# A change to a kernel

A Trainium2 kernel in Tile. Each change is traced through the code before it is run; then its result is given, and at the end why.

## The inputs

From the reference program:

~~~python
D_MODEL = 2048
BATCH = 1
SEQ = 256
DEPTH = 1
CHUNK = 64
N_MEM = 256
HG_WIDTH = D_MODEL // 2
HG_KDIM = 128
HG_HEADS = HG_WIDTH // HG_KDIM
HG_VDIM = HG_WIDTH // HG_HEADS
LRU_WIDTH = D_MODEL // 2
LRU_BLOCKS = 8
LRU_BLOCK = LRU_WIDTH // LRU_BLOCKS
CONV_WIDTH = 4
LRU_C = 8.0
XA_HEADS = 4
XA_HEAD_DIM = D_MODEL // XA_HEADS
D_FF = 256 * ((8 * D_MODEL // 3 + 255) // 256)
N_BRANCH = 2
IN_COLS = 4 * HG_WIDTH + 2 * LRU_WIDTH + N_BRANCH * D_MODEL
EPS = 1e-6
kernel_name = 'hybrid_hgrn2_rglru_gated_merge_macaron'
~~~

The reference program's inputs, by name, type and shape:

~~~text
x: float32 [1, 256, 2048]
mem: float32 [1, 256, 2048]
ffn1_norm: float32 [1, 2048]
ffn1_w_up: float32 [1, 2048, 11264]
ffn1_w_down: float32 [1, 5632, 2048]
mix_norm: float32 [1, 2048]
w_in: float32 [1, 2048, 10240]
b_gate: float32 [1, 2, 2048]
hgrn_lb_logits: float32 [2, 1024]
hgrn_norm: float32 [1, 1024]
conv_w: float32 [1, 4, 1024]
conv_b: float32 [1, 1024]
lru_wa: float32 [1, 8, 128, 128]
lru_ba: float32 [1, 1024]
lru_wx: float32 [1, 8, 128, 128]
lru_bx: float32 [1, 1024]
lru_lambda: float32 [1, 1024]
w_branch_a: float32 [1, 1024, 2048]
w_branch_b: float32 [1, 1024, 2048]
w_out: float32 [1, 2048, 2048]
xattn_norm: float32 [1, 2048]
mem_norm: float32 [1, 2048]
xattn_wq: float32 [1, 2048, 2048]
xattn_wkv: float32 [1, 2048, 4096]
xattn_wo: float32 [1, 2048, 2048]
ffn2_norm: float32 [1, 2048]
ffn2_w_up: float32 [1, 2048, 11264]
ffn2_w_down: float32 [1, 5632, 2048]
final_norm: float32 [2048]
~~~

## The kernel

This version passes the check below.

~~~python
from contextlib import ExitStack, contextmanager
from itertools import count
import concourse.bass as bass
import concourse.tile as tile
from concourse import mybir
from concourse._compat import with_exitstack
F32 = mybir.dt.float32
F32R = mybir.dt.float32r
ACT = mybir.ActivationFunctionType
ALU = mybir.AluOpType
P = 128
T = 256
D = 2048
KT = D // P
DFF = 5632
FT = DFF // P
NG = DFF // 512
EPS = 1e-6
HEADS = 4
HD = D // HEADS
LEVELS = [1, 2, 4, 8, 16, 32, 64]
BACC = {"dynamic_dma_scratch_size": 1024}
VEC = {}
_at = 0
for _name, _n in [
    ("ffn1_norm", 16), ("mix_norm", 16), ("xattn_norm", 16), ("mem_norm", 16),
    ("ffn2_norm", 16), ("hgrn_norm", 8), ("lb0", 8), ("lb1", 8), ("lam", 8), ("conv_w", 32),
    ("conv_b", 8), ("ba", 8), ("bx", 8),
    ("ident", P), ("masks", 64 * 5),
]:
    VEC[_name] = (_at, _n)
    _at += _n
NVEC = _at
PAD = 16
def ffn_order():
    out, down = [("plain", 0, p) for p in range(8)], [("down", 0, 1, c, 0) for c in range(4)]
    for g in range(1, NG):
        out += [(("mixed", "fast")[p % 2], g, p) for p in (0, 1, 2, 3, 5, 4, 7, 6)]
        if g > 2 and g % 2:
            down = [("down", g - 2, 2, c, b) for c in range(4) for b in (g - 2, g - 1)]
        n = 2 if g < 3 else 4
        out, down = out + down[:n], down[n:]
    return out + [("down", NG - 2, 2, c, b) for c in range(4) for b in (NG - 2, NG - 1)]
@with_exitstack
def block_kernel(ctx: ExitStack, tc: tile.TileContext, xT, xin, memT, vec, gfin, bgate, lruw, wu1, wd1, win, wv,
                 wg, wab, wout, wq, wk, wvm, wo, wu2, wd2, out_):
    nc = tc.nc
    pe, dve, act, sp = nc.tensor, nc.vector, nc.scalar, nc.sync
    def pool(name, bufs, **kw):
        return ctx.enter_context(tc.tile_pool(name=name, bufs=bufs, **kw))
    const = pool("const", 1)
    rawp = pool("raw", 3)
    hp = pool("h", 3)
    lp = pool("l", 3)
    slots = pool("slots", 24)
    small = pool("small", 2)
    psum = pool("psum", 8, space=bass.MemoryType.PSUM)
    scoped = {}
    @contextmanager
    def scope(**pools):
        with ExitStack() as inner:
            for name, bufs in pools.items():
                scoped[name] = inner.enter_context(tc.tile_pool(name=name, bufs=bufs, reuse_waits="tile"))
            yield
            scoped.clear()
    def slot(dt=F32, name="slot"):
        return slots.tile([P, 1024], dt, name=name, tag="slot")
    def t1(name="t1"):
        return scoped["tmp"].tile([P, T], F32, name=name, tag="t1")
    def bank(name="acc"):
        return psum.tile([P, 512], F32, name=name, tag="acc")
    vt = const.tile([P, NVEC], F32, name="vt")
    small_n = VEC["ident"][0]
    act.dma_start(vt[:, :small_n], vec[:, :small_n])
    def col(name, i=0, n=1):
        a = VEC[name][0] + i
        return vt[:, a:a + n]
    ones = const.tile([P, P], F32, name="ones")
    dve.memset(ones, 1.0)
    warm = bank("warm")
    for _ in range(12):
        pe.matmul(warm[:, :P], ones, ones, start=True, stop=True)
    eps = const.tile([P, 1], F32, name="eps")
    act.activation(eps, ones[:, :1], ACT.Copy, scale=EPS)
    xt = [const.tile([P, 4 * T], F32, name=f"x{q}") for q in range(4)]
    x = [xt[k // 4][:, (k % 4) * T:(k % 4 + 1) * T] for k in range(KT)]
    ident = col("ident", 0, P)
    def split(h, l, raw):
        act.activation(h, raw, ACT.Copy)
        dve.tensor_tensor(out=l, in0=raw, in1=h.bitcast(F32), op=ALU.subtract)
    def split_tiles():
        return hp.tile([P, 2048], F32R, name="h", tag="h"), lp.tile([P, 2048], F32R, name="l", tag="l")
    plan, ahead = [], []
    orders = dict.fromkeys(("ffn1", "ffn2"), ffn_order())
    def plan_ffn(name, wu, wd):
        for e in orders[name]:
            src = wd[e[4], e[3]] if e[0] == "down" else wu[e[1], e[2]]
            plan.append(((name,) + e, src, e[0] == "fast"))
    def plan_columns(name, w, which):
        plan.extend(((name, i), w[i], False) for i in which)
    def plan_rows(name, w, g):
        plan.extend(((name, g, kq), w[g, kq], False) for kq in range(w.shape[1]))
    plan_ffn("ffn1", wu1, wd1)
    for hf in range(2):
        for base in (8, 0):
            plan_columns("in", win, range(base + hf * 4, base + hf * 4 + 4))
        plan_rows("v", wv, hf)
        plan_columns("in", win, range(16 + hf * 4, 20 + hf * 4))
    for hf in range(2):
        for base in (24, 32):
            plan_columns("in", win, range(base + hf * 4, base + hf * 4 + 4))
    for name, w, n in (("gate", wg, 8), ("ab", wab, 8), ("out", wout, 4)):
        for g in range(n):
            plan_rows(name, w, g)
    plan_columns("q", wq, range(KT))
    plan_columns("k", wk, range(KT))
    for name, w in (("mv", wvm), ("o", wo)):
        for g in range(4):
            plan_rows(name, w, g)
    plan_ffn("ffn2", wu2, wd2)
    head, rest = [], {}
    planned = count()
    in_turn = ExitStack()
    def weights(*key):
        while plan and len(ahead) < 2:
            i = next(planned)
            k, src, fast = plan.pop(0)
            if i == 0:
                in_turn.enter_context(tc.manual_schedule(engines={sp.engine, act.engine, dve.engine}))
            if i < len(head):
                head[i]()
            ahead.append((k, prepare(src, fast, 4 if i < 4 else 1)))
            if i in rest:
                rest[i]()
            if i == 7:
                in_turn.close()
        k, w = ahead.pop(0)
        assert k == key, (k, key)
        return w
    def prepare(src, fast, cuts=1):
        raw = rawp.tile([P, 2048], F32, name="raw", tag="raw")
        n = 2048 // cuts
        if not fast:
            h, l = split_tiles()
            for a in range(0, 2048, n):
                sp.dma_start(raw[:, a:a + n], src[:, a:a + n])
                split(h[:, a:a + n], l[:, a:a + n], raw[:, a:a + n])
            return h, l
        sp.dma_start(raw, src)
        td = scoped["td"].tile([P, 2048], F32, name="td", tag="td")
        two = [v[:, a:a + 1024].rearrange("p (i n) -> p i n", i=2) for v, a in ((td, 0), (raw, 512))]
        dve.tensor_tensor(out=two[0], in0=raw[:, None, :512].broadcast_to([P, 2, 512]), in1=two[1], op=ALU.subtract)
        dve.tensor_tensor(out=td[:, 1024:1536], in0=raw[:, 1024:1536], in1=td[:, :512], op=ALU.subtract)
        dve.tensor_tensor(out=td[:, 1536:], in0=raw[:, 1536:], in1=td[:, 1024:1536], op=ALU.subtract)
        h, l = split_tiles()
        split(h[:, 512:], l[:, 512:], raw[:, 512:])
        th = hp.tile([P, 2048], F32R, name="h", tag="h")
        tl = scoped["tl"].tile([P, 2048], F32R, name="tl", tag="tl")
        for a in (0, 1024):
            split(th[:, a:a + 1024], tl[:, a:a + 1024], td[:, a:a + 1024])
        return (h, l), (th, tl)
    done = {}
    def product(xs, w, late=()):
        acc = bank()
        h, l = w
        def high(ks):
            for k in ks:
                pe.matmul(acc, h[:, k * P:(k + 1) * P], xs[k], start=k == 0, stop=False)
        def low(ks):
            for k in ks:
                done["product"] = pe.matmul(acc[:, :T], l[:, k * P:(k + 1) * P], xs[k][:, :T], start=False,
                                            stop=k == KT - 1).ins
        high(range(KT - 4))
        was_late = bool(late)
        if was_late:
            flush(late)
            low(range(KT - 4))
        high(range(KT - 4, KT))
        low(range(KT - 4 if was_late else 0, KT))
        return acc
    def rows_product(accs, xs, w, k0, first, last):
        terms = [(xs[k0 + j], t, j) for j in range(4) for t in range(2)]
        h, l = ([v[:, j * 512:(j + 1) * 512] for j in range(4)] for v in w)
        for x, t, j in terms:
            pe.matmul(accs[t], x[:, t * P:][:, :P], h[j], start=first and j == 0, stop=False)
            pe.matmul(accs[t], x[:, T + t * P:][:, :P], h[j], start=False, stop=False)
        for x, t, j in terms:
            done["product"] = pe.matmul(accs[t], x[:, t * P:][:, :P], l[j], start=False, stop=last and j == 3).ins
    def flush(late):
        while late:
            late.pop(0)()
    def summed(acc, out=None, by=None):
        lo = t1("lo")
        act.activation(lo, acc[:, T:], ACT.Copy)
        out = t1("sum") if out is None else out
        dve.tensor_tensor(out=out, in0=acc[:, :T], in1=lo, op=ALU.add)
        if by is not None:
            dve.tensor_tensor(out=out, in0=out, in1=by, op=ALU.mult)
        return out
    class Operands:
        def __init__(self):
            self.tiles = []
            self.cur = None
        def new(self):
            if len(self.tiles) % 2 == 0:
                self.cur = slot(F32R, "ops")
            t = self.cur[:, (len(self.tiles) % 2) * 512:][:, :512]
            self.tiles.append(t)
            return t
        def add(self, src, gain=None):
            t = self.new()
            if gain is None:
                act.activation(t[:, :T], src, ACT.Copy)
                dve.tensor_tensor(out=t[:, T:], in0=src, in1=t[:, :T].bitcast(F32), op=ALU.subtract)
            else:
                act.activation(t[:, :T], src, ACT.Copy, scale=gain)
                dve.scalar_tensor_tensor(out=t[:, T:], in0=src, scalar=gain, in1=t[:, :T].bitcast(F32),
                                         op0=ALU.mult, op1=ALU.subtract)
            return t
        def add_two(self, acc):
            a = self.new()
            self.new()
            ov = self.cur.rearrange("p (z s c) -> p z s c", z=2, s=2)
            av = acc.rearrange("p (z c) -> p z c", z=2)
            act.activation(ov[:, :, 0], av, ACT.Copy)
            dve.tensor_tensor(out=ov[:, :, 1], in0=av, in1=ov[:, :, 0].bitcast(F32), op=ALU.subtract)
    class Squares:
        def __init__(self):
            self.ss = None
        def add(self, src):
            if self.ss is None:
                self.ss = small.tile([P, T], F32, name="ss", tag="ss")
                act.activation(self.ss, src, ACT.Square)
            else:
                s = t1("sq")
                act.activation(s, src, ACT.Square)
                dve.tensor_tensor(out=self.ss, in0=self.ss, in1=s, op=ALU.add)
        def rstd(self):
            acc = bank()
            pe.matmul(acc[:, :T], ones, self.ss, start=True, stop=True)
            std = t1("std")
            act.activation(std, acc[:, :T], ACT.Sqrt, bias=eps, scale=1.0 / D)
            r = small.tile([P, T], F32, name="rstd", tag="rstd", bufs=3)
            dve.reciprocal(out=r, in_=std)
            return r
        def rstd_tokens(self):
            acc = bank()
            for t in range(2):
                pe.matmul(acc[:, t:t + 1], self.ss[:, t * P:(t + 1) * P], ones[:, :1], start=True, stop=True)
            std = small.tile([P, 2], F32, name="stdt", tag="stdt")
            act.activation(std, acc[:, :2], ACT.Sqrt, bias=eps, scale=1.0 / D)
            r = small.tile([P, 2], F32, name="rtok", tag="rtok")
            dve.reciprocal(out=r, in_=std)
            return r
    FFN_POOLS = dict(td=1, tl=1, ev=1, hd=1)
    class TokenSquares:
        def __init__(self):
            self.ss = small.tile([P, 8 + PAD], F32, name="sst", tag="sst")[:, :8]
        def add(self, c, ts=range(2)):
            for t in ts:
                name = "hd" if "hd" in scoped else "tmp2"
                junk = scoped[name].tile([P, 512], F32, name="junk", tag=name)
                act.activation(junk, xt[c][:, t * 512:(t + 1) * 512], ACT.Square,
                               accum_out=self.ss[:, t * 4 + c:t * 4 + c + 1])
        def rstd_tokens(self, ts=range(2)):
            std = small.tile([P, 2], F32, name="stdt", tag="stdt")
            r = small.tile([P, 2], F32, name="rtok", tag="rtok")
            a, n = ts[0], len(ts)
            s, q = std[:, a:a + n], r[:, a:a + n]
            dve.tensor_reduce(out=s, in_=self.ss[:, 4 * a:4 * (a + n)].rearrange("p (t c) -> p t c", t=n),
                              axis=mybir.AxisListType.X, op=ALU.add)
            act.activation(s, s, ACT.Sqrt, bias=eps, scale=1.0 / D)
            dve.reciprocal(out=q, in_=s)
            return r
    def by_feature(r):
        diag = t1("diag")
        for t in range(2):
            dve.tensor_scalar(out=diag[:, t * P:(t + 1) * P], in0=ident, scalar1=r[:, t:t + 1], scalar2=None,
                              op0=ALU.mult)
        acc = bank()
        pe.matmul(acc[:, :T], ones, diag, start=True, stop=True)
        o = small.tile([P, T], F32, name="rstd", tag="rstd", bufs=3)
        act.activation(o, acc[:, :T], ACT.Copy)
        return o
    def turned(tile, n=2):
        accs = [bank(), bank()]
        for m in range(4):
            for t in range(2):
                pe.transpose(accs[m // 2][:, m % 2 * T + t * P:][:, :P], tile[:, t * 512 + m * P:][:, :P], ident)
        return accs
    def normed(ops, c, gain):
        accs = turned(xt[c])
        for m in range(4):
            ops.add(accs[m // 2][:, m % 2 * T:][:, :T], col(gain, 4 * c + m))
    def operand_pairs(src, gain, q, xg, out):
        for a in src:
            i = len(out)
            g = xg[:, i * 512:(i + 1) * 512]
            for z in range(2):
                act.activation(g[:, z * T:][:, :T], a[:, z * T:(z + 1) * T], ACT.Copy,
                               scale=col(gain, 4 * q + 2 * i + z))
            h, l = slot(F32R, "xh"), slot(F32R, "xl")
            split(h[:, :512], l[:, :512], g)
            out.append((h, l))
        def sums():
            s = slot(name="xs")
            for i, (h, l) in enumerate(out):
                a = [xg[:, i * 512 + j * P:][:, :P] for j in range(4)]
                o = [s[:, i * 512 + j * P:][:, :P] for j in range(4)]
                n = 512 if i else 256
                for to, x, y, op in (((o[0], a[1], a[3], ALU.add), (o[1], o[0], a[0], ALU.subtract),
                                      (o[2], a[1], a[0], ALU.subtract), (o[3], a[2], o[1], ALU.subtract)) if i else
                                     ((o[0], a[0], a[1], ALU.subtract), (o[1], a[2], a[3], ALU.subtract))):
                    dve.tensor_tensor(out=to, in0=x, in1=y, op=op)
                split(h[:, 512:512 + n], l[:, 512:512 + n], s[:, i * 512:i * 512 + n])
        return sums
    def three(products):
        for acc, (ah, al), (bh, bl), start, _ in products:
            pe.matmul(acc, ah, bh, start=start, stop=False)
            pe.matmul(acc, al, bh, start=False, stop=False)
        for acc, (ah, al), (bh, bl), _, stop in products:
            pe.matmul(acc, ah, bl, start=False, stop=stop)
    def part(pair, i, n):
        return [v[:, i * n:(i + 1) * n] for v in pair]
    PRODUCTS = {
        "fast": [(0, 1, 0), (2, 3, 1), (7, 2, 2), (4, 4, 3), (6, 5, 4), (5, 6, 5), (3, 7, 6)],
        "mixed": [(0, 1, 1), (2, 3, 1), (1, 1, 6), (3, 3, 6), (1, 0, 3), (3, 2, 3), (4, 0, 2), (5, 2, 2)],
        "plain": [(0, 1, 0), (2, 3, 0), (1, 1, 3), (3, 3, 3), (0, 0, 1), (2, 2, 1), (1, 0, 2), (3, 2, 2)],
    }
    def ffn(name, pairs, sq, then, begin=(), sums=()):
        order = orders[name]
        uses = {}
        for e in order:
            if e[0] != "down":
                for i, (_, _, n) in enumerate(PRODUCTS[e[0]]):
                    uses.setdefault((e[1], n), []).append((e[2], i))
        hids, accs = {}, {}
        late = []
        rstd = None
        def activate(sg, gate, up, t):
            act.activation(sg, gate, ACT.Silu, scale=rstd[:, t:t + 1])
            dve.scalar_tensor_tensor(out=sg, in0=up, scalar=rstd[:, t:t + 1], in1=sg, op0=ALU.mult, op1=ALU.mult)
        def turn(g, hid):
            for y in range(2):
                acc = bank()
                for z in range(2):
                    for t in range(2):
                        pe.transpose(acc[:, z * T + t * P:][:, :P], hid[t][:, (2 * y + z) * P:][:, :P], ident)
                o = slot(F32R, "hidop")
                ov = o.rearrange("p (z s c) -> p z s c", z=2, s=2)
                av = acc.rearrange("p (z c) -> p z c", z=2)
                act.activation(ov[:, :, 0], av, ACT.Copy)
                dve.tensor_tensor(out=ov[:, :, 1], in0=av, in1=ov[:, :, 0].bitcast(F32), op=ALU.subtract)
                hids[2 * g + y] = o
        def tick():
            for i in range(len(late)):
                n, f = late.pop(0)
                if n > 1:
                    late.append((n - 1, f))
                else:
                    f()
        for at, e in enumerate(order):
            w = weights(name, *e)
            kind = e[0]
            following = order[at + 1][0] if at + 1 < len(order) else None
            if kind != "down":
                g, p = e[1:]
                fast = kind == "fast"
                products = []
                for i, (a, b, n) in enumerate(PRODUCTS[kind]):
                    u = uses[g, n]
                    if u[0] == (p, i):
                        accs[n] = bank()
                    products.append((accs[n], part(pairs[p], a, P), part(w[b // 4] if fast else w, b % 4, 512),
                                     u[0] == (p, i), u[-1] == (p, i)))
                three(products)
                last = at + 1 == len(order) or order[at + 1][1] != g or following == "down"
                if kind == "fast" and p == 7 or last:
                    if p == 7 or kind == "plain":
                        ev = scoped["ev"].tile([P, 2048], F32, name="ev", tag="ev")
                        e0, e1, e2, e3 = (ev[:, i * 512:(i + 1) * 512] for i in range(4))
                        if rstd is None:
                            rstd = sq.rstd_tokens()
                if kind == "fast" and p == 7:
                    act.activation(e0, accs[0], ACT.Copy)
                    dve.tensor_tensor(out=e1, in0=accs[5], in1=e0, op=ALU.add)
                    dve.tensor_tensor(out=e2, in0=accs[4], in1=e1, op=ALU.add)
                elif last:
                    if kind == "plain":
                        activate(e0, accs[0], accs[1], 0)
                        activate(e3, accs[3], accs[2], 1)
                    else:
                        for o, n, x in ((e0, 1, e0), (e1, 3, e1), (e1, 2, e1)):
                            dve.tensor_tensor(out=o, in0=accs[n], in1=x, op=ALU.add)
                        activate(e0, e0, e1, 0)
                        for o, n, x in ((e3, 6, e2), (e2, 3, e2)):
                            dve.tensor_tensor(out=o, in0=accs[n], in1=x, op=ALU.add)
                        activate(e3, e3, e2, 1)
                    late.append((4 if g else 2, lambda g=g, hid=(e0, e3): turn(g, hid)))
            else:
                first, n, c, block = e[1:]
                if block == first:
                    accs["down"] = [bank(), bank()]
                for t in range(2):
                    products = []
                    for k in range(4):
                        a = hids[2 * block + k // 2][:, k % 2 * 512:][:, :512]
                        products.append((accs["down"][t], (a[:, t * P:][:, :P], a[:, T + t * P:][:, :P]),
                                         part(w, k, 512), block == first and k == 0, block == first + n - 1 and k == 3))
                    three(products)
                    if block == first + n - 1:
                        o = xt[c][:, t * 512:(t + 1) * 512]
                        dve.scalar_tensor_tensor(out=o, in0=accs["down"][t], scalar=0.5, in1=o, op0=ALU.mult,
                                                 op1=ALU.add)
                        if block == NG - 1:
                            then(c, t)
            if sums and not begin:
                sums.pop(0)()
            flush(begin)
            tick()
    pairs1, sq1 = [], TokenSquares()
    xq, sums1 = {}, []
    def head_x(p):
        q = p // 2
        if p % 2 == 0:
            xq[q] = slot(name="xf"), slot(name="xg"), []
        src, xg, out = xq[q]
        a = p % 2 * 512
        sp.dma_start(src[:, a:a + 512], xT[:, p * 512:(p + 1) * 512])
        sums = operand_pairs([src[:, a:a + 512]], "ffn1_norm", q, xg, out)
        if p % 2:
            sums1.append(sums)
        pairs1.append(out[-1])
    def head_residual(i):
        for c in (2 * i, 2 * i + 1):
            for t in range(2):
                sp.dma_start(xt[c][:, t * 512:(t + 1) * 512], xin[t * P:(t + 1) * P, c * 512:(c + 1) * 512])
            sq1.add(c)
        if i:
            sp.dma_start(vt[:, small_n:NVEC], vec[:, small_n:])
    head += [lambda p=p: head_x(p) for p in range(8)]
    for i in range(2):
        rest[4 + i] = lambda i=i: head_residual(i)
    for q, i in enumerate((6, 8, 9, 11)):
        rest[i] = lambda q=q: sums1[q]()
    par = const.tile([P, 96], F32, name="par")
    lb, oml, c8, nc8 = (par[:, i * 8:(i + 1) * 8] for i in range(4))
    w = [par[:, 32 + i * 8:40 + i * 8] for i in range(8)]
    def parameters():
        l0, l1, lam = col("lb0", 0, 8), col("lb1", 0, 8), col("lam", 0, 8)
        dve.tensor_tensor(out=w[0], in0=l0, in1=l1, op=ALU.max)
        dve.tensor_tensor(out=w[1], in0=l0, in1=w[0], op=ALU.subtract)
        dve.tensor_tensor(out=w[2], in0=l1, in1=w[0], op=ALU.subtract)
        act.activation(w[1], w[1], ACT.Exp)
        act.activation(w[2], w[2], ACT.Exp)
        dve.tensor_tensor(out=w[2], in0=w[1], in1=w[2], op=ALU.add)
        dve.reciprocal(out=w[2], in_=w[2])
        dve.tensor_tensor(out=lb, in0=w[1], in1=w[2], op=ALU.mult)
        dve.tensor_scalar(out=oml, in0=lb, scalar1=-1.0, scalar2=1.0, op0=ALU.mult, op1=ALU.add)
        act.activation(w[3], lam, ACT.Abs)
        act.activation(w[3], w[3], ACT.Exp, scale=-1.0)
        dve.tensor_scalar(out=w[4], in0=w[3], scalar1=2.0, scalar2=None, op0=ALU.add)
        dve.reciprocal(out=w[4], in_=w[4])
        dve.tensor_tensor(out=w[4], in0=w[3], in1=w[4], op=ALU.mult)
        dve.tensor_tensor(out=w[5], in0=w[4], in1=w[4], op=ALU.mult)
        dve.tensor_scalar(out=w[6], in0=w[5], scalar1=1.0 / 19, scalar2=None, op0=ALU.mult)
        for k in range(8, 0, -1):
            dve.scalar_tensor_tensor(out=w[6], in0=w[6], scalar=1.0 / (2 * k + 1), in1=w[5],
                                     op0=ALU.add, op1=ALU.mult)
        dve.scalar_tensor_tensor(out=w[6], in0=w[6], scalar=1.0, in1=w[4], op0=ALU.add, op1=ALU.mult)
        dve.tensor_scalar(out=w[7], in0=lam, scalar1=0.0, scalar2=None, op0=ALU.min)
        dve.scalar_tensor_tensor(out=w[7], in0=w[6], scalar=-2.0, in1=w[7], op0=ALU.mult, op1=ALU.add)
        dve.tensor_scalar(out=c8, in0=w[7], scalar1=8.0, scalar2=None, op0=ALU.mult)
        dve.tensor_scalar(out=nc8, in0=w[7], scalar1=-8.0, scalar2=None, op0=ALU.mult)
    xs2, sq2 = Operands(), TokenSquares()
    late2 = []
    def to_mix(c, t):
        sq2.add(c, [t])
        if t == 0:
            return
        if c == 0:
            parameters()
        if c < 3:
            normed(xs2, c, "mix_norm")
        else:
            late2.append(lambda: normed(xs2, c, "mix_norm"))
    with scope(**FFN_POOLS):
        ffn("ffn1", pairs1, sq1, to_mix)
    middle = ExitStack()
    middle.enter_context(scope(tmp=8, tmp2=2, scores=1, extra=2))
    xs = xs2.tiles
    side = []
    def pump(n):
        while n > 0 and side:
            try:
                with tc.issue_after(done["product"]):
                    n -= n if next(side[0]) else 1
            except StopIteration:
                side.pop(0)
    def heads(t):
        return t.rearrange("p (h t) -> p h t", h=4)
    Q, F, G, XB, GB = ({} for _ in range(5))
    v = [scoped["extra"].tile([P, 1024], F32, name=f"v{t}", tag="extra") for t in range(2)]
    rs = {}
    def proj(i):
        acc = product(xs, weights("in", i), late2)
        if not rs:
            rs["t"] = sq2.rstd_tokens()
            rs["f"] = by_feature(rs["t"])
        return acc
    def unit_silu(to, base, i):
        hf, h = divmod(i, 4)
        if h == 0:
            to[hf] = slot(name="silu")
        s = summed(proj(base + i), by=rs["f"])
        o = heads(to[hf])[:, h]
        act.activation(o, s, ACT.Sigmoid)
        dve.tensor_tensor(out=o, in0=o, in1=s, op=ALU.mult)
    def unit_f(i):
        hf, h = divmod(i, 4)
        if h == 0:
            F[hf] = slot(name="f")
        s = summed(proj(8 + i), by=rs["f"])
        o = heads(F[hf])[:, h]
        act.activation(s, s, ACT.Sigmoid)
        dve.tensor_scalar(out=o, in0=s, scalar1=oml[:, i:i + 1], scalar2=lb[:, i:i + 1], op0=ALU.mult, op1=ALU.add)
    def unit_plain(to, base, i):
        hf, h = divmod(i, 4)
        if h == 0:
            to[hf] = slot(name="plain")
        summed(proj(base + i), out=heads(to[hf])[:, h], by=rs["f"])
    vacc = {}
    def unit_v(g, kq):
        if kq == 0:
            vacc[g] = [bank(), bank()]
        rows_product(vacc[g], xs, weights("v", g, kq), 4 * kq, kq == 0, kq == 3)
        if kq == 3:
            for t in range(2):
                act.activation(v[t][:, g * 512:(g + 1) * 512], vacc[g][t], ACT.Copy, scale=rs["t"][:, t:t + 1])
    gates = {}
    def unit_gate(g, kq):
        if kq == 0:
            vacc["gate", g] = [bank(), bank()]
            if g % 2 == 0:
                vacc["bias"] = slot(name="bgate")
                sp.dma_start(vacc["bias"], bgate[:, g * 512:(g + 2) * 512])
        accs = vacc["gate", g]
        rows_product(accs, xs, weights("gate", g, kq), 4 * kq, kq == 0, kq == 3)
        if kq == 3:
            o = gates[g] = slot(name="gate")
            for t in range(2):
                dve.scalar_tensor_tensor(out=o[:, t * 512:(t + 1) * 512], in0=accs[t], scalar=rs["t"][:, t:t + 1],
                                         in1=vacc["bias"][:, g % 2 * 512:][:, :512], op0=ALU.mult, op1=ALU.add)
            act.activation(o, o, ACT.Sigmoid)
    Y = {}
    def hgrn(hf):
        q, f = Q[hf], F[hf]
        kk = slot(name="k")
        dve.tensor_scalar(out=kk, in0=f, scalar1=-1.0, scalar2=1.0, op0=ALU.mult, op1=ALU.add)
        yield
        S = scoped["scores"].tile([P, 3 * 512], F32, name="S", tag="S")
        Sv = S.rearrange("p (g h t) -> p g h t", g=3, h=4)
        qv, kv = heads(q), heads(kk)
        for g in range(2):
            acc = bank()
            for h in range(4):
                pe.matmul(acc[:, h * P:(h + 1) * P], kv[:, h, g * P:(g + 1) * P], qv[:, h, g * P:(g + 1) * P],
                          start=True, stop=True)
            dve.tensor_tensor(out=Sv[:, g], in0=acc.rearrange("p (h t) -> p h t", h=4),
                              in1=ident[:, None, :].broadcast_to([P, 4, P]), op=ALU.mult)
            yield
        dve.tensor_tensor(out=q, in0=q, in1=f, op=ALU.mult)
        yield
        tots = slot(name="tots")
        tot, at = f, 0
        for li, n in enumerate(LEVELS):
            acc = bank()
            if n >= 32:
                for g in range(2):
                    for h in range(4):
                        i = g * 4 + h
                        for a in range(0, P, 2 * n):
                            s = g * P + a
                            pe.matmul(acc[a:a + n, i * n:(i + 1) * n], kv[:, h, s:s + n], qv[:, h, s + n:s + 2 * n],
                                      start=True, stop=True)
                for a in range(0, P, 2 * n):
                    act.activation(S[a:a + n, :1024].rearrange("p (i t) -> p i t", t=P)[:, :, a + n:a + 2 * n],
                                   acc[a:a + n, :8 * n].rearrange("p (i n) -> p i n", n=n), ACT.Copy)
                yield
            for g in range(2 if n < 32 else 0):
                for h in range(4):
                    i = g * 4 + h
                    r = qv[:, h, g * P:(g + 1) * P].rearrange("p (j two n) -> p j two n", two=2, n=n)[:, :, 1]
                    pe.matmul(acc[:, i * 64:(i + 1) * 64], kv[:, h, g * P:(g + 1) * P], r, start=True, stop=True)
            if n < 32:
                part = scoped["tmp2"].tile([P, 512], F32, name="part", tag="part")
                dve.tensor_tensor(out=part.rearrange("p (i t) -> p i t", i=8),
                                  in0=acc.rearrange("p (i t) -> p i t", i=8),
                                  in1=col("masks", li * 64, 64)[:, None, :].broadcast_to([P, 8, 64]), op=ALU.mult)
                yield
                to = S[:, :1024].rearrange("p (i two n) -> p i two n", two=2, n=n)[:, :, 1]
                dve.tensor_tensor(out=to, in0=to, in1=part.rearrange("p (i n) -> p i n", n=n), op=ALU.add)
                yield
            pairs = tot.rearrange("p (j two) -> p j two", two=2)
            for t, side_of, by in ((q, 1, 0), (kk, 0, 1)):
                o = t.rearrange("p (j two n) -> p j two n", two=2, n=n)[:, :, side_of]
                dve.tensor_tensor(out=o, in0=o, in1=pairs[:, :, by:by + 1].broadcast_to([P, 512 // n, n]), op=ALU.mult)
                yield
            if n < 64:
                new = tots[:, at:at + 512 // n]
                at += 512 // n
                dve.tensor_tensor(out=new, in0=pairs[:, :, 0], in1=pairs[:, :, 1], op=ALU.mult)
                tot = new
        acc = bank()
        for h in range(4):
            pe.matmul(acc[:, h * P:(h + 1) * P], kv[:, h, :P], qv[:, h, P:], start=True, stop=True)
        act.activation(S[:, 1024:], acc, ACT.Copy)
        yield True
        y = Y["a", hf] = slot(name="ya")
        for pair in range(2):
            os, squares = [], []
            for z in range(2):
                h = pair * 2 + z
                c = (hf * 4 + h) * P
                o = bank()
                pe.matmul(o[:, :T], v[0][:, c:c + P], Sv[:, ::2, h, :], start=True, stop=False)
                pe.matmul(o[:, P:T], v[1][:, c:c + P], Sv[:, 1, h, :], start=False, stop=True)
                os.append(o)
                s = t1("osq")
                act.activation(s, o[:, :T], ACT.Square)
                squares.append(s)
            yield True
            ss = bank()
            for z in range(2):
                pe.matmul(ss[:, z * T:(z + 1) * T], ones, squares[z], start=True, stop=True)
            std = scoped["tmp2"].tile([P, 512], F32, name="ostd", tag="part")
            act.activation(std, ss, ACT.Sqrt, bias=eps, scale=1.0 / P)
            yield
            for z in range(2):
                h = pair * 2 + z
                o = heads(y)[:, h]
                r = std[:, z * T:(z + 1) * T]
                dve.reciprocal(out=r, in_=r)
                dve.tensor_tensor(out=o, in0=os[z][:, :T], in1=r, op=ALU.mult)
                dve.scalar_tensor_tensor(out=o, in0=o, scalar=col("hgrn_norm", hf * 4 + h), in1=heads(G[hf])[:, h],
                                         op0=ALU.mult, op1=ALU.mult)
                yield
    def lru(hf):
        xb = heads(XB[hf])
        xc, r, i, a = slot(name="xc"), slot(name="r"), slot(name="i"), slot(name="a")
        lw = slot(name="lw")
        sp.dma_start(lw, lruw[:, hf * 1024:(hf + 1) * 1024])
        for n in range(4):
            b = hf * 4 + n
            o = heads(xc)[:, n]
            act.activation(o, xb[:, n], ACT.Identity, bias=col("conv_b", b), scale=col("conv_w", b))
            for j in range(1, 4):
                dve.scalar_tensor_tensor(out=o[:, j:], in0=xb[:, n, :T - j], scalar=col("conv_w", j * 8 + b),
                                         in1=o[:, j:], op0=ALU.mult, op1=ALU.add)
            yield
        yield True
        for to, wi, bias in ((r, 0, "ba"), (i, 4, "bx")):
            for n in range(4):
                if n % 2 == 0:
                    acc = bank()
                o = acc[:, n % 2 * T:][:, :T]
                pe.matmul(o, lw[:, (wi + n) * P:(wi + n + 1) * P], heads(xc)[:, n], start=True, stop=True)
                act.activation(heads(to)[:, n], o, ACT.Sigmoid, bias=col(bias, hf * 4 + n))
        for n in range(4):
            b = hf * 4 + n
            act.activation(heads(a)[:, n], heads(r)[:, n], ACT.Exp, scale=c8[:, b:b + 1])
            act.activation(heads(r)[:, n], heads(r)[:, n], ACT.Tanh, scale=nc8[:, b:b + 1])
        m = slot(name="m")
        act.activation(m, a, ACT.Square)
        dve.scalar_tensor_tensor(out=m, in0=m, scalar=1.0, in1=r, op0=ALU.add, op1=ALU.mult)
        yield
        act.activation(m, m, ACT.Sqrt)
        dve.memset(heads(m)[:, :, 0:1], 1.0)
        dve.memset(heads(a)[:, :, 0:1], 0.0)
        dve.tensor_tensor(out=xc, in0=xc, in1=i, op=ALU.mult)
        yield
        dve.tensor_tensor(out=xc, in0=xc, in1=m, op=ALU.mult)
        yield
        dve.tensor_tensor_scan(out=r, data0=a, data1=xc, initial=0.0, op0=ALU.mult, op1=ALU.add)
        yield
        yield
        y = Y["b", hf] = slot(name="yb")
        act.activation(GB[hf], GB[hf], ACT.Gelu_apprx_tanh)
        dve.tensor_tensor(out=y, in0=r, in1=GB[hf], op=ALU.mult)
        yield
    units = []
    for hf in range(2):
        units += [lambda i=i: unit_f(i) for i in range(hf * 4, hf * 4 + 4)]
        units += [lambda i=i: unit_silu(Q, 0, i) for i in range(hf * 4, hf * 4 + 4)]
        units += [lambda hf=hf, kq=kq: unit_v(hf, kq) for kq in range(4)]
        units += [lambda i=i: unit_silu(G, 16, i) for i in range(hf * 4, hf * 4 + 4)]
        units += [lambda hf=hf: side.append(hgrn(hf))]
    for hf in range(2):
        units += [lambda i=i: unit_plain(XB, 24, i) for i in range(hf * 4, hf * 4 + 4)]
        units += [lambda i=i: unit_plain(GB, 32, i) for i in range(hf * 4, hf * 4 + 4)]
        units += [lambda hf=hf: side.append(lru(hf))]
    for g in range(8):
        units += [lambda g=g, kq=kq: unit_gate(g, kq) for kq in range(4)]
    for u in units:
        u()
        pump(2)
    pump(1 << 30)
    ys = Operands()
    for which in "ab":
        for h in range(8):
            ys.add(heads(Y[which, h // 4])[:, h % 4])
    merged = Operands()
    late = []
    def merge(c, accs):
        m = slot(name="merge")
        for t in range(2):
            o = m[:, t * 512:(t + 1) * 512]
            g = [gates[2 * c + b][:, t * 512:(t + 1) * 512] for b in range(2)]
            dve.tensor_tensor(out=o, in0=accs[0][t], in1=g[0], op=ALU.mult)
            dve.tensor_tensor(out=g[1], in0=accs[1][t], in1=g[1], op=ALU.mult)
            dve.tensor_tensor(out=o, in0=o, in1=g[1], op=ALU.add)
        def turn():
            for acc in turned(m):
                merged.add_two(acc)
        late.append(turn)
    accs = []
    for g in range(8):
        accs.append([bank(), bank()])
        for kq in range(2):
            rows_product(accs[-1], ys.tiles[8 * (g % 2):], weights("ab", g, kq), 4 * kq, kq == 0, kq == 1)
            flush(late)
        if g % 2:
            merge(g // 2, accs)
            accs = []
    def to_residual(c, accs):
        for t in range(2):
            o = xt[c][:, t * 512:(t + 1) * 512]
            dve.tensor_tensor(out=o, in0=accs[t], in1=o, op=ALU.add)
    xs3, sq3 = Operands(), TokenSquares()
    for c in range(4):
        accs = [bank(), bank()]
        for kq in range(4):
            rows_product(accs, merged.tiles, weights("out", c, kq), 4 * kq, kq == 0, kq == 3)
            flush(late)
        to_residual(c, accs)
        sq3.add(c)
        late.append(lambda c=c: normed(xs3, c, "xattn_norm"))
    qs = Operands()
    ms, sqm = Operands(), Squares()
    for m in range(KT):
        acc = product(xs3.tiles, weights("q", m), late)
        if m == 0:
            rstd = by_feature(sq3.rstd_tokens())
            dve.tensor_scalar(out=rstd, in0=rstd, scalar1=HD ** -0.5, scalar2=None, op0=ALU.mult)
        qs.add(summed(acc, by=rstd))
        if m % 4 == 0:
            mt = slot(name="mem")
            sp.dma_start(mt, memT[:, m * T:(m + 4) * T])
        mk = heads(mt)[:, m % 4]
        ms.add(mk, col("mem_norm", m))
        sqm.add(mk)
    ks = Operands()
    for m in range(KT):
        acc = product(ms.tiles, weights("k", m))
        if m == 0:
            rmem, rmtok = sqm.rstd(), sqm.rstd_tokens()
        ks.add(summed(acc, by=rmem))
    probs = {}
    def scores(h):
        p = slot(name="p")
        pv = p.rearrange("p (t m) -> p t m", t=4)
        for t in range(2):
            acc = bank()
            for j in range(4):
                d = h * 4 + j
                a, b = t * P, T + t * P
                pe.matmul(acc, qs.tiles[d][:, a:a + P], ks.tiles[d], start=(j == 0), stop=False)
                pe.matmul(acc[:, :T], qs.tiles[d][:, b:b + P], ks.tiles[d][:, :T], start=False, stop=(j == 3))
            s = summed(acc, out=pv[:, t])
            st = small.tile([P, 4], F32, name="st", tag="st", bufs=4)
            dve.tensor_reduce(out=st[:, 0:1], in_=s, axis=mybir.AxisListType.X, op=ALU.max)
            dve.tensor_scalar(out=st[:, 1:2], in0=st[:, 0:1], scalar1=-1.0, scalar2=None, op0=ALU.mult)
            act.activation(s, s, ACT.Exp, bias=st[:, 1:2], accum_out=st[:, 2:3])
            dve.reciprocal(out=st[:, 3:4], in_=st[:, 2:3])
            dve.tensor_scalar(out=s, in0=s, scalar1=st[:, 3:4], scalar2=None, op0=ALU.mult)
            yield
        acc = bank()
        for mt in range(2):
            for t in range(2):
                pe.transpose(acc[:, mt * T + t * P:][:, :P], pv[:, t, mt * P:(mt + 1) * P], ident)
        ps = slot(F32R, "ps")
        psv = ps.rearrange("p (m t) -> p m t", m=2)
        av = acc.rearrange("p (m t) -> p m t", m=2)
        act.activation(psv[:, :, :T], av, ACT.Copy)
        dve.tensor_tensor(out=psv[:, :, T:], in0=av, in1=psv[:, :, :T].bitcast(F32), op=ALU.subtract)
        probs[h] = ps
        yield
    side += [scores(h) for h in range(HEADS)]
    vs = {}
    for g in range(4):
        accs = [bank(), bank()]
        for kq in range(4):
            rows_product(accs, ms.tiles, weights("mv", g, kq), 4 * kq, kq == 0, kq == 3)
            pump(1)
        for t in range(2):
            s = slot(F32R, "vs")
            f = scoped["tmp2"].tile([P, 512], F32, name="vf", tag="part")
            act.activation(f, accs[t], ACT.Copy, scale=rmtok[:, t:t + 1])
            act.activation(s[:, :512], f, ACT.Copy)
            dve.tensor_tensor(out=s[:, 512:], in0=f, in1=s[:, :512].bitcast(F32), op=ALU.subtract)
            vs[g, t] = s
    pump(1 << 30)
    os = Operands()
    for h in range(HEADS):
        for j in range(4):
            acc = bank()
            for t in range(2):
                ps = probs[h][:, t * 512:(t + 1) * 512]
                s = vs[h, t]
                pe.matmul(acc, s[:, j * P:(j + 1) * P], ps, start=(t == 0), stop=False)
                pe.matmul(acc[:, :T], s[:, 512 + j * P:512 + (j + 1) * P], ps[:, :T], start=False, stop=(t == 1))
            os.add(summed(acc))
    pairs2, sums2, sq4 = [], [], TokenSquares()
    def to_ffn(c):
        out = []
        sums2.append(operand_pairs(turned(xt[c]), "ffn2_norm", c, slot(name="xg"), out))
        pairs2.extend(out)
        if c < 2:
            sums2.pop(0)()
    for c in range(4):
        accs = [bank(), bank()]
        for kq in range(4):
            rows_product(accs, os.tiles, weights("o", c, kq), 4 * kq, kq == 0, kq == 3)
            flush(late)
        to_residual(c, accs)
        sq4.add(c)
        late.append(lambda c=c: to_ffn(c))
    middle.close()
    sq5 = TokenSquares()
    gains = []
    def to_out(c, t):
        if c % 2 == t == 0:
            gains.append(slot(name="gfin"))
            sp.dma_start(gains[-1], gfin[:, c * 512:c * 512 + 1024])
        g = gains[c // 2][:, c % 2 * 512:][:, :512]
        sq5.add(c, [t])
        y = [xt[i][:, t * 512:(t + 1) * 512] for i in range(4)]
        if c < 3:
            dve.tensor_tensor(out=y[c], in0=y[c], in1=g, op=ALU.mult)
        if c == 2 and t:
            root = small.tile([P, 1], F32, name="root", tag="root")
            act.activation(root, y[c][:, :1], ACT.Abs)
            act.activation(root, root, ACT.Sqrt)
        if c == 3:
            r = sq5.rstd_tokens([t])[:, t:t + 1]
            dve.scalar_tensor_tensor(out=y[3], in0=y[3], scalar=r, in1=g, op0=ALU.mult, op1=ALU.mult)
            act.activation(y[0], y[0], ACT.Copy, scale=r)
            dve.tensor_scalar(out=y[2], in0=y[2], scalar1=r, scalar2=None, op0=ALU.mult)
            act.activation(y[1], y[1], ACT.Copy, scale=r)
            for i, q in ((3, sp), (0, act), (2, sp), (1, act)):
                q.dma_start(out_[t * P:(t + 1) * P, i * 512:(i + 1) * 512], y[i])
    with scope(**FFN_POOLS):
        ffn("ffn2", pairs2, sq4, to_out, late, sums2)
def _layout(inputs):
    import numpy as np
    a = {k: np.asarray(v) for k, v in inputs.items()}
    def columns(w):
        k, m = w.shape
        return np.ascontiguousarray(w.reshape(k // P, P, m // P, P).transpose(2, 1, 0, 3)).reshape(m // P, P, k)
    def rows(w):
        m = w.shape[1]
        w = w.reshape(-1, 4, P, m // 512, 512).transpose(3, 0, 2, 1, 4)
        return np.ascontiguousarray(w).reshape(m // 512, -1, P, 2048)
    def up(w):
        w = w.reshape(8, 2, P, 2, NG, 512)[:, :, :, ::-1]
        return np.ascontiguousarray(w.transpose(4, 0, 2, 1, 3, 5)).reshape(NG, 8, P, 2048)
    def down(w):
        w = w.reshape(NG, 4, P, 4, 512)
        return np.ascontiguousarray(w.transpose(0, 3, 2, 1, 4)).reshape(NG, 4, P, 2048)
    def by_turns(u, v):
        return np.ascontiguousarray(np.stack([t.reshape(-1, 4, 512) for t in (u, v)], axis=2)).reshape(-1, 2 * D)
    def features(t):
        return np.ascontiguousarray(t[0].T.reshape(KT, P, T).transpose(1, 0, 2)).reshape(P, KT * T)
    def vector(t):
        return t.reshape(-1, P).T
    vec = np.zeros((P, NVEC), np.float32)
    def put(name, t):
        at, n = VEC[name]
        vec[:, at:at + n] = t
    for name in ("ffn1_norm", "mix_norm", "xattn_norm", "mem_norm", "ffn2_norm", "hgrn_norm", "conv_w", "conv_b"):
        put(name, vector(a[name][0]))
    put("lb0", vector(a["hgrn_lb_logits"][0]))
    put("lb1", vector(a["hgrn_lb_logits"][1]))
    put("ba", vector(a["lru_ba"][0]))
    put("bx", vector(a["lru_bx"][0]))
    put("lam", vector(a["lru_lambda"][0]))
    put("ident", np.eye(P, dtype=np.float32))
    s, t = np.arange(P)[:, None], np.arange(64)[None, :]
    put("masks", np.concatenate([(s // n == 2 * (t // n)) for n in LEVELS[:5]], axis=1).astype(np.float32))
    w = a["w_in"][0]
    win = columns(np.concatenate([w[:, :2048], w[:, 3072:6144]], axis=1))
    wg = rows(by_turns(w[:, 6144:8192], w[:, 8192:]))
    bgate = by_turns(*(np.broadcast_to(b, (P, D)) for b in a["b_gate"][0]))
    lruw = np.stack([a["lru_wa"][0].reshape(2, 4, P, P), a["lru_wx"][0].reshape(2, 4, P, P)], axis=1)
    lruw = lruw.transpose(3, 0, 1, 2, 4)
    wab = rows(by_turns(a["w_branch_a"][0], a["w_branch_b"][0]))
    wkv = a["xattn_wkv"][0]
    return {
        "xT": features(a["x"]), "xin": np.ascontiguousarray(a["x"][0]), "memT": features(a["mem"]), "vec": vec,
        "gfin": np.ascontiguousarray(np.broadcast_to(a["final_norm"], (P, D))),
        "bgate": bgate,
        "lruw": np.ascontiguousarray(lruw).reshape(P, 16 * P),
        "wu1": up(a["ffn1_w_up"][0]), "wd1": down(a["ffn1_w_down"][0]),
        "win": win, "wv": rows(w[:, 2048:3072]), "wg": wg, "wab": wab, "wout": rows(a["w_out"][0]),
        "wq": columns(a["xattn_wq"][0]), "wk": columns(wkv[:, :D]), "wvm": rows(wkv[:, D:]),
        "wo": rows(a["xattn_wo"][0]),
        "wu2": up(a["ffn2_w_up"][0]), "wd2": down(a["ffn2_w_down"][0]),
    }
def kernel(**inputs):
    import numpy as np
    import concourse.bacc as bacc
    from concourse.bass_utils import run_bass_kernel_spmd
    arrays = _layout(inputs)
    nc = bacc.Bacc("TRN2", target_bir_lowering=False, num_devices=1, **BACC)
    args = [
        nc.dram_tensor(n, t.shape, mybir.dt.from_np(t.dtype), kind="ExternalInput").ap() for n, t in arrays.items()
    ]
    args.append(nc.dram_tensor("out", (T, D), F32, kind="ExternalOutput").ap())
    with tile.TileContext(nc) as tc:
        block_kernel(tc, *args)
    r = run_bass_kernel_spmd(nc, [arrays], core_ids=[0])
    return unlayout(np.asarray(r.results[0]["out"]))
def unlayout(o):
    return o.reshape(1, T, D)
~~~

## The check

Each version is built for the chip and then run in the instruction-level simulator with its race detector on. The run must end, and the outputs must be finite and agree with the reference within bounds. A version can fail by a data race, a semaphore race, a deadlock, NaN or inf, wrong values, a read of memory that it has not written, or a refusal by the build. The simulator fills memory that was never written with NaN and refuses most reads of bytes that still belong to an earlier tile. Tile gives a tile its slot at its first write; tiles of one tag take their slots in the order in which the code first writes them, while other ready work may be reordered; a deadlock over slots is found when the kernel is built.

## Change 1, to the kernel above

~~~diff
--- before.py
+++ after.py
@@ -441,7 +441,7 @@
     head += [lambda p=p: head_x(p) for p in range(8)]
     for i in range(2):
         rest[4 + i] = lambda i=i: head_residual(i)
-    for q, i in enumerate((6, 8, 9, 11)):
+    for q, i in enumerate((4, 6, 7, 8)):
         rest[i] = lambda q=q: sums1[q]()
     par = const.tile([P, 96], F32, name="par")
     lb, oml, c8, nc8 = (par[:, i * 8:(i + 1) * 8] for i in range(4))
~~~

### Trace

1. Diff, one hunk. The tuple `(6, 8, 9, 11)` in the loop over `rest` becomes `(4, 6, 7, 8)`. The keys of the dict `rest` change, and with them the plan index at which `sums1[0..3]` run. Touched by those calls: tag "slot" (tile `xs`), the tiles `xh`/`xl` at columns 512 onward, and the dict entries already put there. No shape, PSUM bank or semaphore is named.

2. What `rest` holds. The lines before the hunk are `for i in range(2): rest[4 + i] = lambda i=i: head_residual(i)`, so rest[4] = head_residual(0) and rest[5] = head_residual(1). The changed loop then assigns rest[4], rest[6], rest[7], rest[8]. Does a key collide? The old keys 6, 8, 9, 11 were disjoint from 4 and 5. The new key 4 is not: `rest[i] = lambda q=q: sums1[q]()` replaces the entry, so rest[4] is sums1[0] and head_residual(0) has no reference left. In `weights`, `if i in rest: rest[i]()` is the only caller, so head_residual(0) is never run.

3. Are the sums available at their new times? `head[i]()` runs before `rest[i]()`. sums1 gains an entry at p = 1, 3, 5, 7. Trip i=4: sums1[0] has existed since i=1. i=6: sums1[1], since i=3. i=7: sums1[2], since i=5. i=8: sums1[3], since i=7. Every index is in range. The first "fast" entry comes in group 1, at plan index 9 (`("mixed", "fast")[p % 2]` with p=1), and it uses `pairs[1]`; its sums were traced at i=4. Columns 512 onward are therefore written before use.

4. Could the earlier sums starve tag "slot" under `manual_schedule`? First writes by trip: p0 four, p1 two, and so on; 16 after p4, then xs0 makes 17, p5 19, p6 23, xs1 24, p7 26 against 24 slots. By p7, xf0, xg0 and xs0 have their last readers earlier in written order (the gain copies and sums1[0]), and likewise xf1, xg1 and xs1 through sums1[1]. The long-lived tiles after p7 are 16 `xh`/`xl`, so two free slots are found. No cycle appears here.

5. What did head_residual(0) write? With i=0 it loops `for c in (2 * i, 2 * i + 1)`, that is c=0 and c=1: `sp.dma_start(xt[c][:, t * 512:(t + 1) * 512], xin[...])` and `sq1.add(c)`. The branch `if i:` (tail of `vt`, including `ident`) belongs to head_residual(1) and still runs at trip 5. So the missing bytes are all of `xt[0]` and `xt[1]`, plus columns `t * 4 + c` = 0, 1, 4, 5 of `sq1.ss`.

6. Does any other line write them first? `xt` tiles come from `const` as `x0..x3`, without a memset. FFN operands come from xT through `xf`, not from `xt`, so the up products do not hide or reveal the loss. `sq1.ss` is `small.tile([P, 8 + PAD], ...)`, also without a memset; only c=2 and c=3 are added, giving columns 2, 3, 6, 7.

7. First reader. At order index 7, entry ("plain", 0, 7), `last` is true since `order[at + 1][1] != g`, `rstd is None`, and `rstd = sq.rstd_tokens()` runs. With ts=range(2), a=0 and n=2, the line `dve.tensor_reduce(out=s, in_=self.ss[:, 4 * a:4 * (a + n)]...` reads columns 0 to 7. Four of these were never written; it is the first use of tag "sst" in `small`, so no earlier value is there either. The sum, the Sqrt and the reciprocal take in whatever lies there.

8. Second reader. The first "down" with c=0, after group 1, issues `dve.scalar_tensor_tensor(out=o, in0=accs["down"][t], scalar=0.5, in1=o, ...)` with o inside `xt[0]`. Its in1 is read without any earlier write; the same follows for c=1. Those bytes are unwritten at that read on every schedule, as no earlier instruction writes them.

9. Ranking. The missing writes are certain, not timing-dependent; slots and ordering of the moved sums hold. NaN would spread from these reads, but the read of unwritten memory is the event met first, whether it shows in the build's tracking or in the simulator at the reduce. Forecast: the version fails by reading `sq1.ss` columns 0, 1, 4, 5, and `xt[0]`, `xt[1]`, that no instruction has written, because key 4 of `rest` was overwritten.

Verdict before the run: it reads memory that it has not written, or goes out of bounds (chance of passing: 2 in 100).

### Result

The version read memory that it had not written, or went out of bounds.

~~~text
RuntimeError: Attempt to read data for sbuf tensor sst_99 (id: 13) accessed memory that's partially uninitialized
~~~

## Trying a fix

Step 2 found it: key 4 of `rest` loses `head_residual(0)`. The message's `sst_99` is likely step 7's `sq1.ss`, partly unwritten because columns 0, 1, 4 and 5 have no writer. Trip 4 has to run both callbacks; chaining them keeps every index of the changed tuple.

~~~diff
--- before.py
+++ after.py
@@ -443,5 +443,5 @@
         rest[4 + i] = lambda i=i: head_residual(i)
     for q, i in enumerate((4, 6, 7, 8)):
-        rest[i] = lambda q=q: sums1[q]()
+        rest[i] = lambda q=q, first=rest.get(i, lambda: None): (first(), sums1[q]())
     par = const.tile([P, 96], F32, name="par")
     lb, oml, c8, nc8 = (par[:, i * 8:(i + 1) * 8] for i in range(4))
~~~

Trip 4 loads `xt[0]` and `xt[1]`, adds their squares, then runs `sums1[0]`, so both unwritten reads vanish. The added work takes no tile of tag "slot": 24 are first written by `xs1`, and p7 can reuse those of `xf0` and `xg0`, whose readers come earlier. All sums precede plan index 9. The remaining risk is a hidden ordering or slot fault in the manually scheduled opening, which looks small. Chance of passing: 93 in 100.

The patched version passed the check.

The run confirms that chaining the two callbacks at key 4 ends the unwritten reads, and that all four moved sums fit at their new trips; the patched version was not run on a chip. The patch cures the fault: `head_residual(0)` runs again and no ordering wait is put in by hand. It gives up no part of the change, and the code shows no other key assigned twice.

## Why change 1 failed

The rule comes from the code: a dict keeps one value per key, and `if i in rest: rest[i]()` is the only caller, so a second assignment to a key drops the first callback with all its writes. Before the change these lines were protected by the keys `(6, 8, 9, 11)`, disjoint from 4 and 5.

A chip would be harmed too (not run): by the code, `xt[0]` and `xt[1]` are never loaded, so the outputs are built on stale bytes.

The trace in hindsight. The forecast was right, by the right cause. Step 2 decided it by seeing key 4 assigned twice; steps 5 to 7 hold and carried it to the reduce over eight columns, four of them unwritten.

The recount of step 4 agrees: 16, 17, 19, 23, 24 and 26 tiles of tag "slot". The patched version keeps all four new keys and passes, which bears out that the earlier sums find their slots. Plan index 9 for the first "fast" entry, in step 3, also agrees, but step 3 is wrong to rest its conclusion on that entry as the first reader of columns 512 onward. The "mixed" products with `a` = 4 and 5 read columns 512 to 767, so the first reader is `("mixed", 1, 0)` at plan index 8, on `pairs[0]`. The conclusion still holds, because `sums1[0]` writes those columns at trip 4, and all four sums are called before the products of plan index 8.

Step 9 left open where the fault would show. The message names no stage, but a refused read of data, reported as such and not as a refusal by the build, points to the simulator. The unwritten `xt[0]` and `xt[1]` of step 8 were not reported by the failing run; the patched version lacks that fault as well, because `head_residual(0)` loads both tiles.

To carry over. When a change moves the keys of deferred callbacks kept in a dict, compare the new keys with those other loops put in the same dict; an overwritten key silently drops its loads and writes, so list what the lost callback alone wrote and who reads it first.
